# A change to a kernel

A Trainium2 kernel in raw Bass. Each change is traced through the code before it is run; then its result is given, and at the end why.

## The inputs

From the reference program:

~~~python
D_MODEL = 1024
BATCH = 1
SEQ = 1024
DEPTH = 1
GRID_W = 64
CTX_LEN = 256
N_HEADS = 8
N_KV_HEADS = 2
HEAD_DIM = 64
GROUP = N_HEADS // N_KV_HEADS
ATTN_W = N_HEADS * HEAD_DIM
KV_W = N_KV_HEADS * HEAD_DIM
WINDOW = 128
BLOCK = 128
HYENA_W = D_MODEL // 2
HYENA_ORDER = 2
FILTER_BANDS = 16
FILTER_EMB = 1 + 2 * FILTER_BANDS
FILTER_HIDDEN = 64
DECAY_TARGET = 1e-2
FAST_DECAY_PCT = 0.3
SLOW_DECAY_PCT = 1.5
ROPE_BASE = 10000.0
AXIS_ROT = HEAD_DIM // 2
N_EXPERTS = 16
EC_CAPACITY = 2
D_FF = 2048
N_BRANCHES = 2
EPS = 1e-6
NEG = -1e30
OFF_Q = 3 * HYENA_W
OFF_K = OFF_Q + ATTN_W
OFF_V = OFF_K + KV_W
OFF_G = OFF_V + KV_W
IN_W = OFF_G + N_BRANCHES * D_MODEL
kernel_name = 'hybrid_hyena_swa_ec_dit_layer'
~~~

The reference program's inputs, by name, type and shape:

~~~text
x: float32 [1, 1024, 1024]
c: float32 [1, 1024]
ctx: float32 [1, 256, 1024]
c_ctx: float32 [1024]
ada_w: float32 [1, 1024, 6144]
ada_b: float32 [1, 6144]
norm1: float32 [1, 1024]
norm2: float32 [1, 1024]
w_in: float32 [1, 1024, 4352]
conv_w: float32 [1, 3, 1536]
conv_b: float32 [1, 1536]
filt_w1: float32 [1, 33, 64]
filt_b1: float32 [1, 64]
filt_w2: float32 [1, 64, 64]
filt_b2: float32 [1, 64]
filt_w3: float32 [1, 64, 64]
filt_b3: float32 [1, 64]
filt_freq: float32 [1, 64]
filt_out: float32 [1, 64, 2048]
hyena_bias: float32 [1, 2, 512]
q_norm: float32 [1, 64]
k_norm: float32 [1, 64]
attn_sink: float32 [1, 8]
w_branch_a: float32 [1, 512, 1024]
w_branch_b: float32 [1, 512, 1024]
w_out: float32 [1, 1024, 1024]
router: float32 [1, 1024, 16]
w_gate: float32 [1, 16, 1024, 2048]
w_up: float32 [1, 16, 1024, 2048]
w_down: float32 [1, 16, 2048, 1024]
~~~

## The kernel

This version passes the check below. Parts that the changes do not touch are left out, as marked.

~~~python
from contextlib import ExitStack
import numpy as np
import concourse.bass as bass
from concourse import mybir
P = 128
D = 1024
L = 1024
LC = 256
KD = D // P
NT = L // P
NTC = LC // P
NTA = NT + NTC
# ... lines 13 to 31 left out
FH = 64
EPS = 1e-6
TWO_PI = 2.0 * np.pi
PI_HI = 6.28125
PI_LO = TWO_PI - PI_HI
MAGIC = 1.5 * 2.0 ** 23
H2 = 2 * FH
# ... lines 39 to 42 left out
ROT = HD // 2
# ... lines 44 to 51 left out
UW = 256
QKV_UNITS = QKV // UW
HY_UNITS = OFF_Q // UW
G_UNITS = 2 * D // UW
UNITS = QKV_UNITS + HY_UNITS + G_UNITS
FH2 = FF // D
# ... lines 58 to 64 left out
def unit_column(u):
    if u < QKV_UNITS:
        return OFF_Q + u * UW
    if u < QKV_UNITS + HY_UNITS:
        return (u - QKV_UNITS) * UW
    return OFF_G + (u - QKV_UNITS - HY_UNITS) * UW
def shape_constants():
# ... lines 72 to 75 left out
    feat = np.concatenate([t, np.cos((fr * w).astype(f)), -np.sin((fr * w).astype(f))], axis=-1).astype(f)
# ... lines 77 to 86 left out
    dft = np.stack([m for a in angles for m in (np.cos(a), np.sin(a))])
# ... lines 88 to 93 left out
    return {
# ... lines 95 to 97 left out
        "rope_cos": np.cos(ang).astype(f),
        "rope_sin": np.sin(ang).astype(f),
# ... lines 100 to 102 left out
def build(nc, A, out):
    root = ExitStack()
    with root:
# ... lines 106 to 113 left out
        def scope(stack):
            def sb(name, shape, dt=F32):
                return stack.enter_context(nc.sbuf_tensor(name, shape, dt))
            def ps(name, shape, dt=F32):
                return stack.enter_context(nc.psum_tensor(name, shape, dt))
# ... lines 119 to 122 left out
        g["gate_dram"] = nc.dram_tensor("gate_dram", [2 * D, L], F32).ap()
        g["yb_dram"] = nc.dram_tensor("yb_dram", [NH * HD, L], F32).ap()
        g["mb_dram"] = nc.dram_tensor("mb_dram", [D, L // 2], F32).ap()
        g["xn2_dram"] = nc.dram_tensor("xn2_dram", [L, D], F32).ap()
# ... lines 127 to 132 left out
        g["g1row"] = sb("g1row", [P, D])
        g["g2row"] = sb("g2row", [P, D])
        right, filters = ExitStack(), ExitStack()
        g["hid"] = right.enter_context(nc.sbuf_tensor("hid", [H2, L // 2], F32, side="right"))
        with ExitStack() as s12:
            sb12, _ = scope(s12)
            g["qkv"] = sb12("qkv", [P, NTA, QKV])
            g["sil"] = sb12("sil", [P, 2, KD])
            with ExitStack() as s:
                sbh, _ = scope(s)
                with ExitStack() as below:
                    g["ada"] = scope(below)[0]("ada", [P, 2 * D // 512, KD, 512])
                g["h_hi"] = sbh("h_hi", [P, KD, LA], F32R)
                g["h_lo"] = sbh("h_lo", [P, KD, LA], F32R)
                front(g)
            g["tf"] = right.enter_context(nc.sbuf_tensor("dft_in", [P, 10, FC, LQ], F32, side="right"))
            g["decay"] = filters.enter_context(nc.sbuf_tensor("decay_in", [P, NT, HY], F32, side="right"))
            g["fpm"] = filters.enter_context(nc.sbuf_tensor("fpm", [H2, ORD, 2, HY], F32, side="right"))
            attention(g)
            give_back()
        with ExitStack() as s:
            sby, _ = scope(s)
            with ExitStack() as below:
                sbw, _ = scope(below)
                g["wo_hi"], g["wo_lo"] = (sbw(n, [P, KD, D], F32R) for n in ("wo_hi", "wo_lo"))
            g["ya"] = sby("ya", [P, NCH, L])
            with ExitStack() as below:
                sbw, _ = scope(below)
                g["yb"], g["wa"], g["wb"] = (sbw(n, [P, NCH, D]) for n in ("yb_in", "w_a", "w_b"))
            hyena(g, right, filters)
            g["late"] = root.enter_context(nc.sbuf_tensor("late", [P, L], F32, side="right"))
# ... lines 164 to 176 left out
def three(pe, out, a_hi, a_lo, b_hi, b_lo, start, stop):
    pe.matmul(out, a_hi, b_hi, start=start, stop=False)
    pe.matmul(out, a_hi, b_lo, start=False, stop=False)
    return pe.matmul(out, a_lo, b_hi, start=False, stop=stop)
def front(g):
    nc, sem, A = g["nc"], g["sem"], g["A"]
    ident, ones, cols1, cols2, mod = g["ident"], g["ones"], g["cols1"], g["cols2"], g["mod"]
    h_hi, h_lo, sil, qkv = g["h_hi"], g["h_lo"], g["sil"], g["qkv"]
    GROUPS = [(h, k) for h in range(3) for k in range(KD)]
    SECTIONS = 2 * D // 512
    EARLY = 8
    groups = [(u, t, None) for u in range(2) for t in range(NT // 2)]
    groups += [(u, t, None) for u in range(2) for t in range(NT // 2, NT)]
    groups += [(2, t, None) for t in range(NTA)]
# ... lines 191 to 196 left out
    BANKS = 6
    def bank(i):
        return i % 3 if i < EARLY else (i - EARLY) % BANKS
    def user_before(i):
        return max((j + 1 for j in range(i) if bank(j) == bank(i)), default=0)
    with ExitStack() as s:
        sb, ps = g["scope"](s)
        sig = sb("sig", [P, 2 * KD])
        ss, rt, r0, tt = (sb(n, [P, NTA]) for n in ("ss", "rt", "r0", "tt"))
        scale = sb("mod_scale", [P, KD, 2])
        ssq, root, rstd, tmp = (sb(n, [P, NTA, NG]) for n in ("ssq", "q_root", "rstd", "q_tmp"))
        w = sb("w_raw", [P, 2, KD, UW])
        w_hi, w_lo = [sb("w_hi0", [P, KD, UW], F32R)], [sb("w_lo0", [P, KD, UW], F32R)]
        with ExitStack() as below:
            sbb, _ = g["scope"](below)
            w_hi.append(sbb("w_hi1", [P, KD, UW], F32R))
            w_lo.append(sbb("w_lo1", [P, KD, UW], F32R))
# ... lines 214 to 216 left out
            ada2 = sbb("ada_rest", [P, KD, UW])
            acc = sbb("ada_acc", [P, 2, UW])
            wrow = sbb("wrow", [P, NG, HD])
            cos, sin = sbb("cos", [P, NT, ROT]), sbb("sin", [P, NT, ROT])
            xn = sbb("xn", [P, NG, HD])
        x = sb("x_in", [P, NTA, D])
        hf = sb("hf", [P, 3, 512])
        rows1, rows2 = sb("rows1", [80, P]), sb("rows2", [56, P])
        junk = sb("junk", [P, D])[:]
        t1 = work[:, 0:L]
        gs = zs
        diag = work[:, 0:D].rearrange("p (b k n) -> p b k n", b=2, k=4)
        sq = work[:, 0:NG * HD]
        rope = [work[:, NG * ROT * i:NG * ROT * (i + 1)].rearrange("p (h d) -> p h d", d=ROT) for i in range(4)]
        spare = g["qkv"][:].rearrange("p t n -> p (t n)")
        feat, w1 = spare[0:EMB, 0:L], spare[0:EMB, L:L + 2 * H2].rearrange("e (a h) -> e a h", a=2)
        w2, w3 = (spare[0:H2, 6144 + H2 * i:6144 + H2 * i + H2] for i in range(2))
# ... lines 234 to 240 stand in the diff
        pz = ps("p_z", [P, BANKS, 512])
        p_sec, p_x = pz[:, 0:3], pz[:, 3:6]
        rows_in, rows2_in = sem("rows_in"), sem("rows2_in")
        f_zero, f_in = sem("f_zero"), sem("f_in")
        fz_ready, f_step, sin_ready = sem("fz_ready"), sem("f_step"), sem("sin_ready")
        ada_in = [sem(f"ada_in{i}") for i in range(2 * SECTIONS)]
        x_in = [sem(f"x_in{i}") for i in range(NTA // 2)]
        consts = sem("consts")
        rows_t, cols_ready = sem("rows_t"), sem("cols_ready")
        sig_ready, sil_ready = sem("sig_ready"), sem("sil_ready")
        section_done, section_copied, mod_t = sem("section_done"), sem("section_copied"), sem("mod_t")
        mod_ready = sem("mod_ready")
        ss_ready, root_ready, norm_step, xn_ready = sem("ss_ready"), sem("root_ready"), sem("norm_step"), sem("xn_ready")
        x_t, h_f, h_f_act, hi_ready, lo_ready = sem("x_t"), sem("h_f"), sem("h_f_act"), sem("h_hi_ready"), sem("h_lo_ready")
# ... lines 255 to 257 left out
        w_hi_ready, w_lo_ready = sem("w_hi_ready"), sem("w_lo_ready")
        group_done, evacuated = sem("group_done"), sem("evacuated")
        ada2_in, acc_step, acc_ready, sums_done = sem("ada2_in"), sem("acc_step"), sem("acc_ready"), sem("sums_done")
        mod2_ready, diag_ready, g_done, g_copied = sem("mod2_ready"), sem("diag_ready"), sem("g_done"), sem("g_copied")
        small_in, sq_ready, ssq_ready = sem("small_in"), sem("sq_ready"), sem("ssq_ready")
# ... lines 263 to 267 left out
        ADA = 4 * D // UW
# ... lines 269 to 273 left out
        with nc.Block() as block:
            @block.sync
            def _(sp):
# ... lines 277 to 283 left out
                sp.dma_start(rows2[48:56, :], A["hyena_bias"].rearrange("o r (j p) -> (o r j) p", p=P)).then_inc(rows2_in, 16)
                def load_section(i, half):
                    rows = slice(D // 2 * half, D // 2 * half + D // 2)
                    src = A["ada_w"][0][rows, 512 * i:512 * i + 512].rearrange("(k p) n -> p k n", p=P)
                    sp.dma_start(ada[:, i, KD // 2 * half:KD // 2 * half + KD // 2], src).then_inc(ada_in[2 * i + half], 16)
                def load_x(i):
                    src = A["x"][0, 2 * P * i:2 * P * i + 2 * P, :] if 2 * i < NT else A["ctx"][0]
                    sp.dma_start(x[:, 2 * i:2 * i + 2, :], src.rearrange("(t p) d -> p t d", p=P)).then_inc(x_in[i], 16)
                load_section(0, 0)
                load_section(0, 1)
                load_x(0)
# ... lines 295 to 305 stand in the diff
                    if u >= 2:
                        sp.wait_ge(w_lo_ready, u - 1)
                    c = unit_column(u)
# ... lines 309 to 323 stand in the diff
                        if m:
                            sp.wait_ge(acc_ready, m)
                        c = 2 * D + UW * m
                        sp.dma_start(ada2[:], A["ada_w"][0][:, c:c + UW].rearrange("(k p) n -> p k n", p=P))\
                          .then_inc(ada2_in, 16)
                    if QKV_UNITS <= u < QKV_UNITS + HY_UNITS:
                        for c in range(2):
                            i = 2 * (u - QKV_UNITS) + c
                            sp.wait_ge(z_ready, i + 1)
                            sp.dma_start(g["z_dram"][P * i:P * i + P, :], zs[:, i % 2, :]).then_inc(z_stored[i % 2], 16)
# ... lines 334 to 336 left out
            def _(pool):
# ... lines 338 to 342 left out
                pool.memset(spare[0:H2, L:L + 2 * H2], 0.0).then_inc(f_zero, 1)
                pool.memset(spare[0:H2, 6144:6144 + 2 * H2], 0.0).then_inc(f_zero, 1)
            @block.scalar
            def _(act):
# ... lines 347 to 352 left out
                for i, n in enumerate(("filt_b1", "filt_b2", "filt_b3", "filt_freq")):
                    for h in range(2):
                        act.dma_start(vec[FH * h:FH * h + FH, i:i + 1], A[n].rearrange("o h -> h o")).then_inc(f_in, 16)
                for h in range(2):
                    for t, n in ((w2, "filt_w2"), (w3, "filt_w3")):
                        act.dma_start(t[FH * h:FH * h + FH, FH * h:FH * h + FH], A[n][0]).then_inc(f_in, 16)
                def high_part(u):
                    act.wait_ge(w_in[u % 2], 16 * (u // 2 + 1))
                    if u >= 2:
                        act.wait_ge(group_done, last[u - 2])
                    act.activation(w_hi[u % 2][:], w[:, u % 2], ACT.Copy).then_inc(w_hi_ready, 1)
                def evacuate(i):
                    u, c, h = groups[i]
                    act.wait_ge(group_done, i + 1)
                    src = pz[:, bank(i), :]
                    if u < QKV_UNITS:
                        act.activation(qkv[:, c, UW * u:UW * u + UW], src[:, 0:UW], ACT.Copy).then_inc(evacuated, 1)
                    elif u < QKV_UNITS + HY_UNITS:
                        n = 2 * (u - QKV_UNITS) + c
                        if n:
                            act.wait_ge(z_ready, n)
                        act.activation(ub[:, 1 + 512 * h:513 + 512 * h], src, ACT.Copy).then_inc(evacuated, 1)
                    else:
                        n = 2 * (u - QKV_UNITS - HY_UNITS) + c
                        if n < 2 and h == 0:
                            act.wait_ge(z_stored[n % 2], 16 * (NZ // 2))
                        if n >= 2 and h == 0:
                            act.wait_ge(g_stored[n % 2], 16 * (n // 2))
                        act.activation(gs[:, n % 2, 512 * h:512 * h + 512], src, ACT.Sigmoid).then_inc(evacuated, 1)
                        if h == 1:
                            act.wait_ge(evacuated, i + 1)
                            act.dma_start(g["gate_dram"][P * n:P * n + P, :], gs[:, n % 2, :])\
# ... lines 385 to 401 stand in the diff
                    a, n = tokens(h)
                    if i % 2:
                        v = int(h == 2)
                        act.wait_ge(x_t, i + 1)
                        if i >= 3:
                            act.wait_ge(lo_ready, i - 2)
                        act.activation(hf[:, i % 3, :n], p_x[:, i % 3, :n], ACT.Identity, bias=mod[:, k, v:v + 1],
                                       scale=scale[:, k, v:v + 1]).then_inc(h_f_act, 1)
                        act.wait_ge(h_f_act, i // 2 + 1)
# ... lines 411 to 429 stand in the diff
                    if u == QKV_UNITS + 1 and i == first[u]:
                        act.wait_ge(q_step, 1)
                        act.activation(root[:], ssq[:], ACT.Sqrt).then_inc(q_root, 1)
                    evacuate(i)
                for i in range(2):
                    act.wait_ge(g_stored[i], 16 * (NGT // 2))
            @block.vector
            def _(dve):
                dve.wait_ge(rows_t, 1)
                dve.tensor_copy(cols1[:], p_rows[:, 0:80]).then_inc(cols_ready, 1)
                dve.tensor_copy(cols2[:], p_rows[:, 80:136]).then_inc(cols_ready, 1)
                dve.wait_ge(sig_ready, 1)
                dve.wait_ge(cols_ready, 2)
                dve.tensor_tensor(sil[:].rearrange("p s k -> p (s k)"), cols1[:, 64:80], sig[:], ALU.mult)\
                   .then_inc(sil_ready, 1)
                def weights_low(u):
                    dve.wait_ge(w_hi_ready, u + 1)
                    dve.tensor_tensor(w_lo[u % 2][:], w[:, u % 2], w_hi[u % 2][:].bitcast(F32), ALU.subtract)\
                       .then_inc(w_lo_ready, 1)
                def filter_layer(layer):
                    at = 6 * layer
# ... lines 451 to 470 stand in the diff
                def norm_tokens(a, b):
                    for t in range(a, b):
                        dve.tensor_scalar(x[:, t, :], x[:, t, :], r0[:, t:t + 1], None, ALU.mult).then_inc(xn_ready, 1)
                copy_section(0)
# ... lines 475 to 488 stand in the diff
                dve.wait_ge(mod_ready, 2)
                for v in range(2):
                    dve.scalar_tensor_tensor(out=scale[:, :, v], in0=mod[:, 8:16, v], scalar=1.0,
                                             in1=cols1[:, 48:56], op0=ALU.add, op1=ALU.mult).then_inc(mod_ready, 1)
                dve.wait_ge(mod_ready, 4)
                def modulate(i):
                    h, k = GROUPS[i]
                    v, n = int(h == 2), tokens(h)[1]
                    dve.wait_ge(x_t, i + 1)
                    if i >= 3:
                        dve.wait_ge(lo_ready, i - 2)
                    dve.tensor_scalar(hf[:, i % 3, :n], p_x[:, i % 3, :n], scale[:, k, v:v + 1], mod[:, k, v:v + 1],
                                      ALU.mult, ALU.add).then_inc(h_f, 1)
                def low_part(i):
                    h, k = GROUPS[i]
                    a, n = tokens(h)
                    dve.wait_ge(hi_ready, i + 1)
                    dve.tensor_tensor(h_lo[:, k, a:a + n], hf[:, i % 3, :n], h_hi[:, k, a:a + n].bitcast(F32),
                                      ALU.subtract).then_inc(lo_ready, 1)
                for i in range(len(GROUPS)):
                    if i % 2 == 0:
# ... lines 510 to 524 stand in the diff
                        dve.wait_ge(sums_done, m - 1)
                    a = acc[:, m % 2]
                    dve.tensor_scalar(a, ada2[:, 0, :], sil[:, 0, 0:1], None, ALU.mult).then_inc(acc_step, 1)
                    for k in range(1, KD):
                        dve.wait_ge(acc_step, (KD - 1) * m + k)
                        dve.scalar_tensor_tensor(out=a, in0=ada2[:, k, :], scalar=sil[:, 0, k:k + 1], in1=a,
                                                 op0=ALU.mult, op1=ALU.add)\
                           .then_inc(acc_step if k < KD - 1 else acc_ready, 1)
                def head_squares(i):
                    a = 0 if i < NT else NH
                    w_ = (NG - a) * HD
# ... lines 536 to 543 left out
                def norm_heads(i):
# ... lines 545 to 564 left out
                    c = cos[:, i, :].unsqueeze(1).broadcast_to([P, NG, ROT])
                    s_ = sin[:, i, :].unsqueeze(1).broadcast_to([P, NG, ROT])
# ... lines 567 to 585 left out
                        if q >= 2:
                            dve.wait_ge(g_done, q - 1)
                        dve.tensor_tensor(diag[:, q % 2], ident[:].unsqueeze(1).broadcast_to([P, 4, P]),
                                          mod[:, c:c + 4, 0].unsqueeze(2).broadcast_to([P, 4, P]), ALU.mult)\
                           .then_inc(diag_ready, 1)
                        if q:
                            copy_row(q - 1)
                    copy_row(3)
                dve.memset(ub[:], 0.0).then_inc(padded, 1)
                dve.memset(ssq[:], 1.0).then_inc(ssq_ready, 1)
                dve.wait_ge(ssq_ready, 1)
# ... lines 597 to 602 stand in the diff
                    if u == ROWS_AT:
                        gate_rows()
                    if u == QKV_UNITS:
                        dve.wait_ge(small_in, 16 * (NG + 2))
                        dve.wait_ge(evacuated, first[QKV_UNITS])
                        for i in range(NTA):
                            head_squares(i)
                        dve.wait_ge(ssq_ready, NTA + 1)
                        dve.tensor_scalar(ssq[:], ssq[:], 1.0 / HD, EPS, ALU.mult, ALU.add).then_inc(q_step, 1)
                    if u == QKV_UNITS + 1:
                        inverse_root(dve, q_root, q_step, 1, ssq[:], root[:], rstd[:], tmp[:])
                    if QKV_UNITS < u <= QKV_UNITS + NTA:
# ... lines 615 to 635 left out
                    for m in ada_parts(u):
                        ada_part(m)
            @block.tensor
            def _(pe):
                def column_sums(m):
                    pe.wait_ge(acc_ready, m + 1)
                    for c in range(2):
                        mm = pe.matmul(p_mod[:, 2 * m + c:2 * m + c + 1], acc[:, m % 2, P * c:P * c + P], ones[:, 0:1],
                                       start=True, stop=True)
                    mm.then_inc(sums_done, 1)
                def project(i):
# ... lines 647 to 654 stand in the diff
                        pe.wait_ge(evacuated, user_before(i))
                    hi, lo = w_hi[u % 2], w_lo[u % 2]
                    for k in range(KD):
                        if h is None:
                            mm = three(pe, pz[:, bank(i), 0:UW], h_hi[:, k, P * c:P * c + P], h_lo[:, k, P * c:P * c + P],
                                       hi[:, k, :], lo[:, k, :], k == 0, k == KD - 1)
                        else:
                            mm = three(pe, pz[:, bank(i), :], hi[:, k, P * c:P * c + P], lo[:, k, P * c:P * c + P],
                                       h_hi[:, k, 512 * h:512 * h + 512], h_lo[:, k, 512 * h:512 * h + 512],
                                       k == 0, k == KD - 1)
                    mm.then_inc(group_done, 1)
                    if u and i == last[u] - 1:
                        for m in ada_parts(u - 1):
                            column_sums(m)
                    q = i - first[ROWS_AT] - 1
                    if 0 <= q < 4:
                        pe.wait_ge(diag_ready, q + 1)
                        if q:
# ... lines 673 to 678 stand in the diff
                pe.transpose(p_rows[:, 0:80], rows1[:], ident[0:80, 0:80])
                pe.transpose(p_rows[:, 80:136], rows2[:], ident[0:56, 0:56]).then_inc(rows_t, 1)
                def turn_section(s_):
                    pe.wait_ge(section_copied, s_ + 1)
                    for c in range(4 * s_, 4 * s_ + 4):
                        mm = pe.transpose(p_mod[:, 2 * c:2 * c + 2], mod_rows[:, s_, P * (c % 4):P * (c % 4) + P],
                                          ident[0:2, 0:2])
                    return mm
                pe.wait_ge(sil_ready, 1)
                for s_ in range(SECTIONS):
                    if s_ == 2:
                        pe.wait_ge(f_in, 16 * 15)
                        pe.wait_ge(cols_ready, 2)
                        pe.matmul(p_f[:], w1[:, 0, :], feat[:, 0:512], start=True, stop=False)
                        pe.matmul(p_f[:], w1[:, 1, :], feat[:, 512:L], start=False, stop=True).then_inc(fz_ready, 1)
                    if s_ == 3:
                        pe.wait_ge(sin_ready, 1)
                        pe.matmul(p_f[:], w2, hid[:], start=True, stop=True).then_inc(fz_ready, 1)
                        pe.wait_ge(section_copied, 1)
                    for k in range(KD):
                        if k % (KD // 2) == 0:
                            pe.wait_ge(ada_in[2 * s_ + k // (KD // 2)], 16)
                        mm = pe.matmul(p_sec[0:2, s_ % 3, :], sil[:, :, k], ada[:, s_, k, :],
                                       start=k == 0, stop=k == KD - 1)
                    mm.then_inc(section_done, 1)
                    if s_:
# ... lines 705 to 713 stand in the diff
                    pe.wait_ge(xn_ready, tiles[-1] + 1)
# ... lines 715 to 724 stand in the diff
    dve.wait_ge(step, at + 1)
    dve.tensor_tensor(tmp, r, r, ALU.mult).then_inc(step, 1)
    dve.wait_ge(step, at + 2)
    dve.tensor_tensor(tmp, tmp, v, ALU.mult).then_inc(step, 1)
    dve.wait_ge(step, at + 3)
    dve.tensor_scalar(tmp, tmp, -0.5, 1.5, ALU.mult, ALU.add).then_inc(step, 1)
    dve.wait_ge(step, at + 4)
    dve.tensor_tensor(r, r, tmp, ALU.mult).then_inc(step, 1)
    dve.wait_ge(step, at + 5)
def attention(g):
    nc, sem, A = g["nc"], g["sem"], g["A"]
# ... lines 736 to 738 left out
    with ExitStack() as s:
# ... lines 740 to 754 left out
        fout, fpm = sb("fout", [H2, ORD, 2, HY]), g["fpm"]
        p_s = ps("p_s", [P, 2, 1024])
        p_q, p_w, p_c, p_o = (ps(n, [P, 512]) for n in ("p_turned", "p_window", "p_context", "p_o"))
        small_in, masks, mask_step = sem("sink_in"), sem("masks"), sem("mask_step")
# ... lines 759 to 782 left out
        with nc.Block() as block:
            @block.sync
            def _(sp):
                sp.dma_start(nsink[:].rearrange("p k j -> p (k j)"), A["attn_sink"][0, :].partition_broadcast(P))\
                  .then_inc(small_in, 16)
                sp.dma_start(sel[:].rearrange("m j c -> m (j c)"), A["sel"]).then_inc(small_in, 16)
# ... lines 789 to 820 left out
            def _(act):
                def q_high(n, bank):
# ... lines 823 to 825 left out
                    for kv in range(NKV):
                        ins = act.activation(qS[rows(kv), n % 3, kv].rearrange("p j t -> p (j t)"), bank[rows(kv), :],
# ... lines 828 to 884 left out
            def _(dve):
                def q_low(n, bank):
                    dve.wait_ge(qk_hi, q_job(n))
                    for kv in range(NKV):
                        ins = dve.tensor_tensor(qS[rows(1 - kv), n % 3, kv].rearrange("p j t -> p (j t)"), bank[rows(kv), :],
# ... lines 890 to 946 left out
                dve.wait_ge(small_in, 32)
# ... lines 948 to 974 left out
            def _(pe):
                def turn_q(n, bank):
                    for j in range(GRP):
                        mm = pe.transpose(bank[:, P * j:P * j + P], qkv[:, n, P * j:P * j + P], ident[:])
                    mm.then_inc(qk_turned, 1)
                def turn_k(tiles, bank):
                    for i, t in enumerate(tiles):
                        mm = pe.transpose(bank[:, P * i:P * i + P], qkv[:, t, HD * NH:HD * NG], ident[:])
# ... lines 983 to 1088 left out
        mm = pe.matmul(out, table[:, h, P * c:P * c + P], x[:, h], start=first and h == 0, stop=last and h == FC - 1)
    return mm
def spectra(g, KS, ti):
    nc, sem, A = g["nc"], g["sem"], g["A"]
    hid, fpm, decay, tf, ya = g["hid"], g["fpm"], g["decay"], g["tf"], g["ya"]
    SETS = 2 * ORD
    with ExitStack() as s:
# ... lines 1096 to 1113 left out
        with nc.Block() as block:
# ... lines 1115 to 1128 left out
            def _(pe):
                def filters(i):
                    o, ch = i // 2, HC * (i % 2)
                    for q in range(2):
# ... lines 1133 to 1135 left out
                        for h in range(FC):
                            at = 2 * P * q + P * h
                            for half_ in range(2):
                                rows = slice(FH * half_, FH * half_ + FH)
                                b = pj[:, (n + half_) % 4, h].rearrange("p (z n) -> p z n", z=2)
                                mm = pe.matmul(b, hid[rows, at:at + P], fpm[rows, o, :, ch:ch + HC], start=True, stop=True)
# ... lines 1142 to 1234 left out
def convolve(g, KS, ti):
    nc, sem, A = g["nc"], g["sem"], g["A"]
# ... lines 1237 to 1239 left out
    with ExitStack() as s:
# ... lines 1241 to 1249 left out
        staged = g["hid"]
# ... lines 1251 to 1265 left out
        with nc.Block() as block:
# ... lines 1267 to 1298 left out
            def _(pe):
# ... lines 1300 to 1314 left out
                def forward(k):
                    i, c = divmod(k, FC)
                    for odd in range(2):
                        for bank in range(2):
                            n = first_bank("forward", k) + 2 * odd + bank
# ... lines 1320 to 1323 left out
                            for z in range(2):
                                q = 2 * bank + 1 if odd else 2 * (bank ^ z)
# ... lines 1326 to 1379 left out
            def _(act):
# ... lines 1381 to 1387 left out
                def transformed(k):
                    for odd in range(2):
                        for bank in range(2):
                            n = first_bank("forward", k) + 2 * odd + bank
# ... lines 1392 to 1394 left out
                            act.activation(cp[:, odd, bank], pj[:, n % 2], ACT.Copy).then_inc(emptied, 1)
# ... lines 1396 to 1424 left out
            def _(dve):
# ... lines 1426 to 1428 left out
                def spectral(k):
# ... lines 1430 to 1432 left out
                    for odd in range(2):
                        dve.wait_ge(emptied, first_bank("forward", k) + 2 * odd + 2)
                        one, other = (cp[:, odd, bank].rearrange("p (z n) -> p z n", z=2) for bank in range(2))
# ... lines 1436 to 1485 left out
def merge(g):
    nc, sem, A = g["nc"], g["sem"], g["A"]
# ... lines 1488 to 1490 left out
    wo = ring[:, 0:4].rearrange("p s n -> p (s n)").rearrange("p (k n) -> p k n", n=D)
    XB = 2
    with ExitStack() as s:
        sb, ps = g["scope"](s)
        sb("merge_inputs", [P, 3, NCH, D])
        x_new = sb("x_new", [P, XB, D])
        step = sb("m_step", [P, D])
        mb = step[:].rearrange("p (b n) -> p b n", b=2)
        xn = sb("x_normed", [P, 2, D])
# ... lines 1500 to 1502 left out
        junk = g["late"]
        ss, rt, rs, tmp = (sb(n, [P, NT]) for n in ("ss2", "rt2", "rs2", "tmp2"))
# ... lines 1505 to 1538 left out
        with nc.Block() as block:
# ... lines 1540 to 1573 left out
            def _(pe):
                def project(t, n):
                    if t % 4 == 0 and n == 0:
                        pe.wait_ge(mt_lo, KD * (t // 4 + 1))
                    if t == 0:
                        pe.wait_ge(wo_low, NO * (n + 1))
                    if n == 0:
                        pe.wait_ge(read, M + t - 1 if t >= 2 else M - 2 + t)
                    for k in range(KD):
                        at = slice(P * t, P * t + P)
                        mm = three(pe, pj[:, t % 2, n], mT_hi[:, k, at], mT_lo[:, k, at],
                                   wo_hi[:, k, half(n)], wo_lo[:, k, half(n)], k == 0, k == KD - 1)
                    return mm
                pe.wait_ge(g["merge_in"], 48)
                for kind, t in jobs:
# ... lines 1589 to 1596 left out
                    elif kind == "o":
                        if t == 0:
                            project(0, 0)
                            project(1, 0)
                        elif 2 <= t < NT - 1:
                            project(t, 0)
                        mm = project(t, 1)
                    elif kind == "p":
                        mm = project(t, 0)
# ... lines 1606 to 1627 left out
            def _(act):
# ... lines 1629 to 1641 left out
                for t in range(NT):
# ... lines 1643 to 1645 left out
                    act.activation(junk[:], x_new[:, t % XB, :], ACT.Square, accum_out=ss[:, t:t + 1]).then_inc(sq_ready, 1)
                    act.wait_ge(v_step, 6 * t + 1)
                    act.activation(rt[:, t:t + 1], ss[:, t:t + 1], ACT.Sqrt).then_inc(rt_ready, 1)
# ... lines 1649 to 1658 left out
            def _(dve):
# ... lines 1660 to 1693 left out
                def new_rows(t):
# ... lines 1695 to 1704 left out
                    dve.tensor_scalar(ss[:, c], ss[:, c], 1.0 / D, EPS, ALU.mult, ALU.add).then_inc(v_step, 1)
                    inverse_root(dve, rt_ready, v_step, 6 * t + 1, ss[:, c], rt[:, c], rs[:, c], tmp[:, c], t + 1)
# ... lines 1707 to 1745 left out
def load_unit(sp, g, e, i):
    if i < GU:
        c, q = divmod(i, 2 * HU)
        w = g["A"]["w_gate"] if q < HU else g["A"]["w_up"]
        rows, columns = slice(256 * (q % HU), 256 * (q % HU) + 256), slice(D * c, D * c + D)
    else:
        j = i - GU
        w, rows, columns = g["A"]["w_down"], slice(256 * j, 256 * j + 256), slice(0, D)
# ... lines 1754 to 1813 left out
def experts(g):
    nc, sem, A = g["nc"], g["sem"], g["A"]
    ident, A2, mod, g2row = g["ident"], g["A2"], g["mod"], g["g2row"]
    idx, gate, ring, raw_in = g["idx"], g["gate"], g["ring"], g["raw_in"]
    with ExitStack() as s:
# ... lines 1819 to 1830 left out
        p_y = ps("p_y2", [P, D])
        p_t = ps("p_t2", [P, 2, 512])
        hi_ready, lo_ready, unit_done = sem("hi_ready"), sem("lo_ready"), sem("unit_done")
# ... lines 1834 to 1843 left out
        with nc.Block() as block:
            @block.sync
            def _(sp):
                def body(e, first, last):
                    for i in range(EU):
                        if first and i < RAW:
                            continue
                        sp.wait_ge(lo_ready, EU * e + i - RAW + 1)
# ... lines 1852 to 1854 left out
            def _(pool):
# ... lines 1856 to 1867 left out
                def body(e, first, last):
# ... lines 1869 to 1878 left out
                    add(halves, yo[:, 512:D], 1)
# ... lines 1880 to 1883 left out
            def _(act):
# ... lines 1885 to 1889 left out
                def turn_x(e, q, n, bank):
                    act.wait_ge(turn, n + 1)
                    for k in range(4):
                        ins = act.activation(xf[:, q, k, :], p_t[:, bank, P * k:P * k + P], ACT.Identity,
# ... lines 1894 to 1922 left out
            def _(dve):
                def low_part(e, i):
                    dve.wait_ge(hi_ready, EU * e + i + 1)
                    dve.tensor_tensor(r_lo[:, i % PARTS], ring[:, i % RAW], r_hi[:, i % PARTS].bitcast(F32),
                                      ALU.subtract).then_inc(lo_ready, 1)
# ... lines 1928 to 1935 left out
                def body(e, first, last):
                    for i in range(EU):
# ... lines 1938 to 1966 left out
                        if i == EU - 1:
                            dve.wait_ge(gate_ready, e + 1)
                            for h in range(2) if last else (slice(0, D),):
# ... lines 1970 to 1981 left out
            def _(pe):
                def turn_x(e, q, n, bank):
# ... lines 1984 to 1987 left out
                    for k in range(4):
                        mm = pe.transpose(p_t[:, bank, P * k:P * k + P], xe[:, P * (4 * q + k):P * (4 * q + k) + P],
# ... lines 1990 to 1997 left out
                def body(e, first, last):
                    for i in range(EU):
                        pe.wait_ge(lo_ready, EU * e + i + 1)
                        hi, lo = r_hi[:, i % PARTS], r_lo[:, i % PARTS]
                        if i < GU:
# ... lines 2003 to 2010 left out
                            for k in range(2):
                                kk = 2 * (q % HU) + k
                                for h in range(2):
                                    at = slice(D * k + 512 * h, D * k + 512 * h + 512)
                                    mm = three(pe, out[:, h], x_hi[:, kk, :], x_lo[:, kk, :], hi[:, at], lo[:, at],
                                               kk == 0, kk == KD - 1)
                        elif last and i >= EU - 2:
                            h = i - EU + 2
                            if h == 0:
                                pe.wait_ge(turn_lo, turns(e, (i - GU) // 2))
                                pe.wait_ge(lo_ready, EU * e + EU)
                            for k in range(4):
                                kk, slot = FF // P - 4 + k, (EU - 2 + k // 2) % PARTS
                                at = slice(D * (k % 2) + 512 * h, D * (k % 2) + 512 * h + 512)
                                mm = three(pe, p_y[:, 512 * h:512 * h + 512], a_hi[:, kk, :], a_lo[:, kk, :],
                                           r_hi[:, slot, at], r_lo[:, slot, at], False, kk == FF // P - 1)
                        else:
# ... lines 2028 to 2032 left out
                            for k in range(2):
                                kk = 2 * j + k
                                for h in range(2):
                                    at = slice(D * k + 512 * h, D * k + 512 * h + 512)
                                    mm = three(pe, p_y[:, 512 * h:512 * h + 512], a_hi[:, kk, :], a_lo[:, kk, :],
# ... lines 2038 to 2056 left out
def kernel(**inputs):
# ... lines 2058 to 2062 left out
    A = {n[3:]: nc.dram_tensor(n, a.shape, mybir.dt.from_np(a.dtype), kind="ExternalInput").ap()
         for n, a in arrays.items()}
    out = nc.dram_tensor("out_x", (1, L, D), F32, kind="ExternalOutput").ap()
# ... lines 2066 to 2068 left out
~~~

## The check

Each version is built for the chip and then run in the instruction-level simulator with its race detector on. The run must end, and the outputs must be finite and agree with the reference within bounds. A version can fail by a data race, a semaphore race, a deadlock, NaN or inf, wrong values, a read of memory that it has not written, or a refusal by the build. The simulator fills memory that was never written with NaN and refuses most reads of bytes that still belong to an earlier tile.

## Change 1, to the kernel above

~~~diff
--- before.py
+++ after.py
@@ -234,7 +234,9 @@
         vec = spare[0:H2, 6144 + 2 * H2:6144 + 2 * H2 + 4]
         mod_rows = spare[0:2, 3072:3072 + 512 * SECTIONS].rearrange("o (s n) -> o s n", n=512)
         ada = g["ada"]
-        un, kn, hid = spare[0:H2, 5120:5632], spare[0:H2, 5632:6144], g["hid"]
+        un, kn = ([t[0:H2, 0:512] for t in (a, b, b)]
+                  for a, b in ((spare[:, 5120:5632], junk[:, 0:512]), (spare[:, 5632:6144], junk[:, 512:D])))
+        hid = g["hid"]
         p_rows = ps("p_rows", [P, 512])
         p_f = p_g = p_rows
         p_mod = ps("p_mod", [P, 512])
@@ -295,11 +297,10 @@
                 load_section(1, 0)
                 load_section(1, 1)
                 load_x(1)
+                load_section(2, 0)
                 load_x(2)
-                load_section(2, 0)
+                load_section(2, 1)
                 load_x(3)
-                load_section(2, 1)
-                load_x(4)
                 load_section(3, 0)
                 load_section(3, 1)
                 def load(u):
@@ -309,15 +310,18 @@
                     sp.dma_start(w[:, u % 2], A["w_in"][0][:, c:c + UW].rearrange("(k p) n -> p k n", p=P))\
                       .then_inc(w_in[u % 2], 16)
                 load(0)
+                load_x(4)
                 load(1)
                 load(2)
                 sp.wait_ge(lo_ready, len(GROUPS))
                 for i in range(NG):
                     w_ = A["q_norm"] if i < NH else A["k_norm"]
                     sp.dma_start(wrow[:, i, :], w_[0, :].partition_broadcast(P)).then_inc(small_in, 16)
-                sp.dma_start(cos[:], A["rope_cos"].rearrange("(t p) d -> p t d", p=P)).then_inc(small_in, 16)
-                sp.dma_start(sin[:], A["rope_sin"].rearrange("(t p) d -> p t d", p=P)).then_inc(small_in, 16)
                 for u in range(UNITS):
+                    if u == 1:
+                        sp.wait_ge(sin_ready, 3)
+                        for t, n in ((cos, "rope_cos"), (sin, "rope_sin")):
+                            sp.dma_start(t[:], A[n].rearrange("(t p) d -> p t d", p=P)).then_inc(small_in, 16)
                     if 3 <= u + 2 < UNITS:
                         load(u + 2)
                     for m in ada_parts(u):
@@ -385,17 +389,18 @@
                                .then_inc(g_stored[n % 2], 16)
                 def sine(layer):
                     act.wait_ge(f_step, 6 * (layer + 1))
-                    act.activation(hid[:], un, ACT.Sin).then_inc(sin_ready, 1)
-                for t in range(NTA):
+                    act.activation(hid[:], un[layer], ACT.Sin).then_inc(sin_ready, 1)
+                def square(t):
                     act.wait_ge(x_in[t // 2], 16)
                     if t:
                         act.wait_ge(ss_ready, t)
                     act.activation(junk, x[:, t, :], ACT.Square, accum_out=ss[:, t:t + 1]).then_inc(ss_ready, 1)
+                for t in range(NT):
+                    square(t)
                     if t == 5:
                         sine(0)
                 act.wait_ge(norm_step, 1)
-                act.activation(rt[:], ss[:], ACT.Sqrt).then_inc(root_ready, 1)
-                sine(1)
+                act.activation(rt[:, 0:NT], ss[:, 0:NT], ACT.Sqrt).then_inc(root_ready, 1)
                 high_part(0)
                 act.wait_ge(mod_ready, 4)
                 for i, (h, k) in enumerate(GROUPS):
@@ -411,19 +416,26 @@
                     else:
                         act.wait_ge(h_f, i // 2 + 1)
                     act.activation(h_hi[:, k, a:a + n], hf[:, i % 3, :n], ACT.Copy).then_inc(hi_ready, 1)
-                    if i == 10:
-                        sine(2)
-                    if i == 11:
+                    if i in (4, 6):
+                        square(NT + (i == 6))
+                    if i == 9:
                         act.wait_ge(x_t, KD)
                         high_part(1)
-                    if i >= KD + 3 and i % 2:
-                        evacuate((i - KD - 3) // 2)
-                for i in range((len(GROUPS) - KD - 2) // 2, EARLY):
-                    evacuate(i)
+                    if i == 10:
+                        act.wait_ge(norm_step, 7)
+                        act.activation(rt[:, NT:], ss[:, NT:], ACT.Sqrt).then_inc(root_ready, 1)
+                        evacuate(0)
+                    if i == 11:
+                        evacuate(1)
+                        evacuate(2)
+                    if i >= 13 and i % 2 and (i - 7) // 2 < EARLY:
+                        evacuate((i - 7) // 2)
                 act.wait_ge(padded, 1)
                 for i in range(EARLY, len(groups)):
                     if i == last[0]:
                         high_part(2)
+                    if i in (EARLY + 2, EARLY + 6):
+                        sine(1 + (i == EARLY + 6))
                     u = groups[i][0]
                     if u >= 2 and i == first[u] and u + 1 < UNITS:
                         high_part(u + 1)
@@ -451,20 +463,20 @@
                     dve.wait_ge(fz_ready, layer + 1)
                     if layer:
                         dve.wait_ge(sin_ready, layer)
-                    dve.tensor_scalar(un, p_f[:], vec[:, layer:layer + 1], vec[:, 3:4], ALU.add, ALU.mult)\
+                    dve.tensor_scalar(un[layer], p_f[:], vec[:, layer:layer + 1], vec[:, 3:4], ALU.add, ALU.mult)\
                        .then_inc(f_step, 1)
                     dve.wait_ge(f_step, at + 1)
-                    dve.tensor_scalar(kn, un, 1.0 / TWO_PI, MAGIC, ALU.mult, ALU.add).then_inc(f_step, 1)
+                    dve.tensor_scalar(kn[layer], un[layer], 1.0 / TWO_PI, MAGIC, ALU.mult, ALU.add).then_inc(f_step, 1)
                     dve.wait_ge(f_step, at + 2)
-                    dve.tensor_scalar(kn, kn, -MAGIC, None, ALU.add).then_inc(f_step, 1)
+                    dve.tensor_scalar(kn[layer], kn[layer], -MAGIC, None, ALU.add).then_inc(f_step, 1)
                     dve.wait_ge(f_step, at + 3)
-                    dve.scalar_tensor_tensor(out=un, in0=kn, scalar=-PI_HI, in1=un, op0=ALU.mult, op1=ALU.add)\
+                    dve.scalar_tensor_tensor(out=un[layer], in0=kn[layer], scalar=-PI_HI, in1=un[layer], op0=ALU.mult, op1=ALU.add)\
                        .then_inc(f_step, 1)
                     dve.wait_ge(f_step, at + 4)
-                    dve.scalar_tensor_tensor(out=un, in0=kn, scalar=-PI_LO, in1=un, op0=ALU.mult, op1=ALU.add)\
+                    dve.scalar_tensor_tensor(out=un[layer], in0=kn[layer], scalar=-PI_LO, in1=un[layer], op0=ALU.mult, op1=ALU.add)\
                        .then_inc(f_step, 1)
                     dve.wait_ge(f_step, at + 5)
-                    dve.tensor_scalar(un, un, 3.1415925, -3.1415925, ALU.min, ALU.max).then_inc(f_step, 1)
+                    dve.tensor_scalar(un[layer], un[layer], 3.1415925, -3.1415925, ALU.min, ALU.max).then_inc(f_step, 1)
                 def copy_section(s_):
                     dve.wait_ge(section_done, s_ + 1)
                     dve.tensor_copy(mod_rows[:, s_, :], p_sec[0:2, s_ % 3, :]).then_inc(section_copied, 1)
@@ -475,14 +487,15 @@
                 copy_section(1)
                 dve.wait_ge(f_in, 16 * 15)
                 filter_layer(0)
-                filter_layer(1)
                 copy_section(2)
-                dve.wait_ge(ss_ready, NTA)
-                dve.tensor_scalar(ss[:], ss[:], 1.0 / D, EPS, ALU.mult, ALU.add).then_inc(norm_step, 1)
-                inverse_root(dve, root_ready, norm_step, 1, ss[:], rt[:], r0[:], tt[:])
+                def mean_squares(a, b):
+                    dve.wait_ge(ss_ready, b)
+                    dve.tensor_scalar(ss[:, a:b], ss[:, a:b], 1.0 / D, EPS, ALU.mult, ALU.add).then_inc(norm_step, 1)
+                mean_squares(0, NT)
+                inverse_root(dve, root_ready, norm_step, 1, ss[:, 0:NT], rt[:, 0:NT], r0[:, 0:NT], tt[:, 0:NT])
                 norm_tokens(0, 5)
                 copy_section(3)
-                norm_tokens(5, 7)
+                norm_tokens(5, NT)
                 dve.wait_ge(mod_t, 1)
                 for v in range(2):
                     dve.tensor_tensor(mod[:, 0:16, v], p_mod[:, v:32:2], cols1[:, 0:16], ALU.add).then_inc(mod_ready, 1)
@@ -510,15 +523,17 @@
                         modulate(i)
                     if i:
                         low_part(i - 1)
-                    if i == 2:
-                        norm_tokens(7, NTA)
-                    if i == 6:
+                    if i == 1:
                         weights_low(0)
-                    if i == 8:
-                        filter_layer(2)
-                    if i == 12:
+                    if i == 9:
+                        mean_squares(NT, NTA)
+                    if i == 10:
                         weights_low(1)
+                    if i == 11:
+                        inverse_root(dve, root_ready, norm_step, 7, ss[:, NT:], rt[:, NT:], r0[:, NT:], tt[:, NT:], 2)
+                        norm_tokens(NT, NTA)
                 low_part(len(GROUPS) - 1)
+                filter_layer(1)
                 def ada_part(m):
                     dve.wait_ge(ada2_in, 16 * (m + 1))
                     if m >= 2:
@@ -597,6 +612,8 @@
                 for u in range(UNITS):
                     if 2 <= u + 1 < UNITS:
                         weights_low(u + 1)
+                    if u == 1:
+                        filter_layer(2)
                     if not QKV_UNITS <= u < GATES:
                         for m in ada_parts(u):
                             ada_part(m)
@@ -647,8 +664,6 @@
                     u, c, h = groups[i]
                     if i in (first[u], EARLY + first[u]):
                         pe.wait_ge(w_lo_ready, u + 1)
-                    if i == 0:
-                        pe.wait_ge(lo_ready, KD)
                     if i == EARLY:
                         pe.wait_ge(lo_ready, len(GROUPS))
                     if user_before(i):
@@ -673,6 +688,15 @@
                             pe.wait_ge(g_copied, q)
                         pe.matmul(p_g[:], ones[:], diag[:, q % 2].rearrange("p k n -> p (k n)"), start=True, stop=True)\
                           .then_inc(g_done, 1)
+                def first_three(k):
+                    pe.wait_ge(lo_ready, k + 1)
+                    if k == 0:
+                        pe.wait_ge(w_lo_ready, 1)
+                    for c in range(3):
+                        mm = three(pe, pz[:, bank(c), 0:UW], h_hi[:, k, P * c:P * c + P], h_lo[:, k, P * c:P * c + P],
+                                   w_hi[0][:, k, :], w_lo[0][:, k, :], k == 0, k == KD - 1)
+                        if k == KD - 1:
+                            mm.then_inc(group_done, 1)
                 pe.wait_ge(consts, 3)
                 pe.wait_ge(rows_in, 80)
                 pe.wait_ge(rows2_in, 48)
@@ -705,9 +729,6 @@
                         turn_section(s_ - 1)
                 turn_section(SECTIONS - 1).then_inc(mod_t, 1)
                 for i, (h, k) in enumerate(GROUPS):
-                    if i == 6:
-                        pe.wait_ge(sin_ready, 2)
-                        pe.matmul(p_f[:], w3, hid[:], start=True, stop=True).then_inc(fz_ready, 1)
                     if i >= 3:
                         pe.wait_ge(h_f_act if (i - 3) % 2 else h_f, (i - 3) // 2 + 1)
                     tiles = range(4 * h, min(4 * h + 4, NTA))
@@ -715,10 +736,15 @@
                     for n, t in enumerate(tiles):
                         mm = pe.transpose(p_x[:, i % 3, P * n:P * n + P], x[:, t, P * k:P * k + P], ident[:])
                     mm.then_inc(x_t, 1)
-                    if i > KD and i % 2:
-                        project((i - KD - 1) // 2)
+                    if 3 <= i < 3 + KD:
+                        first_three(i - 3)
+                    if i >= 12 and i % 2 == 0 and (i - 6) // 2 < EARLY:
+                        project((i - 6) // 2)
                 for i in range(EARLY, len(groups)):
                     project(i)
+                    if i == EARLY + 4:
+                        pe.wait_ge(sin_ready, 2)
+                        pe.matmul(p_f[:], w3, hid[:], start=True, stop=True).then_inc(fz_ready, 1)
 def inverse_root(dve, act_root, step, at, v, root, r, tmp, roots=1):
     dve.wait_ge(act_root, roots)
     dve.reciprocal(r, root).then_inc(step, 1)
~~~

### Trace

1. Hunks in order.
- `un`, `kn` become lists of three; layers 1 and 2 live in `junk[:, 0:512]` and `junk[:, 512:D]`.
- SP: x and ada loads reordered; `load_x(4)` follows `load(0)`; cos and sin move to u == 1 behind `sin_ready` 3.
- ACT: `square(8)`, `square(9)` move into groups 4 and 6; a second Sqrt at group 10; `high_part(1)` at 9; evacuations 0..7 rescheduled; `sine(1)`, `sine(2)` at groups 10 and 14 of the late loop.
- DVE: `filter_layer` indexes the lists; `mean_squares` is split; `weights_low` moves to i = 1 and 10; layer 1 follows the last `low_part`, layer 2 comes at u == 1.
- PE: `first_three` accumulates projections 0..2 in banks 0..2 k by k; projections 3..7 follow at i = 12..20; the w3 matmul follows `project(12)`.

2. Lists. `for a, b in (...)` with `(a, b, b)` over the (spare, junk) pairs gives un = [spare 5120:5632, junk low, junk low] and kn = [spare 5632:6144, junk high, junk high]. Each is [128, 512], matching `p_f[:]` and `hid[:]`. The operands start at partition 0, so the `scalar_tensor_tensor` has both SBUF inputs in one quadrant.

3. Do filter operands in `spare` (qkv) survive until the later layers? A qkv row is 768 wide. w3 is 6272..6399, which is tile 8, columns 128..255; vec is 6400..6403, tile 8, columns 256..259. Groups for u = 0, 1 use `range(NT // 2)` and `range(NT // 2, NT)`, so tiles 0..7 only; u = 2 writes columns 512..767. Neither w3 nor vec is hit. w2 is consumed at s_ == 3. feat, w1 and mod_rows are read by PE before the first `group_done`, which `evacuate(0)` waits on. The old un/kn at layer 0 end with `sine(0)`, whose `sin_ready` 1 PE waits on before the first `group_done`.

4. `junk` lifetime. ACT's last square is group 6. DVE has waited `ss_ready` 10 in `mean_squares(NT, NTA)` before `filter_layer(1)` writes junk. Layer 2 overwrites only after `dve.wait_ge(sin_ready, layer)` = 2, so sine(1) has finished reading.

5. Do tensors of the closed `below` stack share bytes with junk? x starts where w_hi1 did: x 40960 B, hf 6144, rows 512 + 512, so junk covers 48128..52224. Below: w_hi1 and w_lo1 end at 16384; three lines are left out; then ada2 8192, acc 2048, wrow 2560, cos 1024, sin 1024, xn 2560. `wrow` is loaded after `lo_ready` 24, before layers 1 and 2, so it must end by 48128: the hidden lines may hold at most 18944 B. Visible uses need about 1026 floats of ub, 2048 of zs and 1280 of work, near 17.4 KB; wrow would then end near 46.6 KB and sin would straddle 48128. That fits the moved cos/sin wait, though the exact sizes are not printed. Cos and sin wait for `sin_ready` 3, past the last junk read. xn belongs to the later head normalisation on DVE, after layer 2 on the same queue; it starts at u > QKV_UNITS, when DVE has waited on `small_in`, posted behind that `sin_ready` wait.

6. x under w_hi1/w_lo1: 16384 B are tiles 0..3. `high_part(1)` waits `x_t` 8, all of h = 0's transposes; `weights_low(1)` waits `w_hi_ready` 2 behind it. Ordered.

7. Norm counts. `mean_squares(0, NT)` gives norm_step 1; `inverse_root` at 1 adds five, to 6; the second mean gives 7. ACT waits exactly 7, raises root_ready to 2, and DVE at i = 11 waits `roots` 2 with at = 7. Is ACT able to reach it? At group 10 it needs h_f 6 from DVE's `modulate(10)`; DVE has passed i = 9, whose ss_ready 10 came from ACT groups 4 and 6. DVE's i = 10 needs w_hi_ready 2 from ACT group 9. No circle. The two halves write `ss`, `rt`, `r0` columns 0..7 and 8..9 separately. Tiles 8, 9 are needed by PE at i = 16 (`xn_ready` 10), and DVE provides them at i = 11.

8. `first_three`. At PE i = 3, k = 0: lo_ready 1 and w_lo_ready 1; DVE makes both at i = 1, needing only group 0 and `high_part(0)`, which precedes ACT's groups. Middle, k = 4 at i = 7: lo_ready 5, from DVE i = 5. Last, k = 7 at i = 10: lo_ready 8, from DVE i = 8, whose modulate needs x_t 9. Good. Banks 0..2 held `p_sec`; the earlier `turn_section(3)` waits `section_copied` 4, so all copies are out. The three open groups sit in three banks, so, as the Trainium skill's PSUM page says, one start flag does not clear another's bits; the interleaved transposes go to banks 3..5. Each c increments `group_done` at k = 7, reaching 3.

9. Removed `lo_ready, KD` wait: `project(3)` follows `first_three(7)` on PE, which already waited 8.

10. Projections 3..7 at i = 12, 14, 16, 18, 20; i = 22 gives 8 and is excluded. Evacuations: 0 at ACT 10, 1 and 2 at 11, 3..7 at 13..21. project(3) needs evacuated 1, project(6) needs 4 (ACT 13, fed by PE 12), project(7) needs 5 (ACT 15, fed by PE 14). Every number appears once, none lags. project(4) needs w_lo_ready 2, from DVE i = 10. project(11) enters bank 3 only after lo_ready 24.

11. Filter chain against the late loop. p_f holds layer 1's sum from s_ == 3 until DVE reads it after `low_part(23)`; the next write of that bank is the w3 matmul behind `sin_ready` 2. ACT waits padded, set by DVE after layer 1, which needs no sine(1). ACT evacuates 8, 9, then sine(1) on f_step 12. PE projects 8..12 with evacuated needs 7, 8, 6, 0, 0, then waits sin_ready 2. DVE at u = 1 first runs `weights_low(2)`, needing `high_part(2)`. If `last[0]` is 12, as the group list implies, ACT does it on group_done 12. Then layer 2 waits fz_ready 3, and sine(2) at ACT 14 waits f_step 18. hid is overwritten only after fz_ready showed its reader complete.

12. Does SP's `sin_ready` 3 wait at u == 1 starve anyone? load(2) is already issued and u = 0's ada parts come earlier. load(3) is first needed by `high_part(3)` at ACT group 16, after sine(2). Closed. `small_in` still reaches 16·(NG + 2) before DVE's u = 3 wait.

13. p_g shares p_f's bank. PE waits `diag_ready`, produced in `gate_rows`, which DVE reaches after layer 2 in the same or a later u. ROWS_AT is not printed; gate rows need the late ada sums, so the w3 matmul comes first.

14. No fault follows from the printed lines. The riskiest access is the filter scratch in `junk` beside the overlaid cos/sin, closed by `sp.wait_ge(sin_ready, 3)`; the residual doubt is the unprinted sizes under `wrow`. The forecast is that the version will pass.

Verdict before the run: it passes the check (chance of passing: 86 in 100).

### Result

The version passed the check.

## Why change 1 passed

A near version failed with a data race:

~~~text
RaceCondition: Single-core race (core 0)
WRITE(sin) without proper synchronization with prior op WRITE(junk) which is DVE instruction #83, but this WRITE is only synchronized with DVE instructions through #77. The current op is SDMA packets on HWDGE queue of SP (qSPDynamicHW) engines 0,1,2,3,4,5,6,7,8,9,10,11,12,13,14,15 (#35 on engine 0).
[cut]
~~~

From that version to this one:

~~~diff
--- before.py
+++ after.py
@@ -318,7 +318,9 @@
                     w_ = A["q_norm"] if i < NH else A["k_norm"]
                     sp.dma_start(wrow[:, i, :], w_[0, :].partition_broadcast(P)).then_inc(small_in, 16)
-                sp.dma_start(cos[:], A["rope_cos"].rearrange("(t p) d -> p t d", p=P)).then_inc(small_in, 16)
-                sp.dma_start(sin[:], A["rope_sin"].rearrange("(t p) d -> p t d", p=P)).then_inc(small_in, 16)
                 for u in range(UNITS):
+                    if u == 1:
+                        sp.wait_ge(sin_ready, 3)
+                        for t, n in ((cos, "rope_cos"), (sin, "rope_sin")):
+                            sp.dma_start(t[:], A[n].rearrange("(t p) d -> p t d", p=P)).then_inc(small_in, 16)
                     if 3 <= u + 2 < UNITS:
                         load(u + 2)
~~~

The weakest place is the scratch for filter layers 1 and 2, which now sits in `junk`. The stack below closes before `x` and `junk` are placed, so `sin` shares bytes with `junk`. The near version's message confirms this by pairing WRITE(sin) with WRITE(junk).

There the `cos` and `sin` loads followed only `sp.wait_ge(lo_ready, len(GROUPS))`. That covers DVE through the last `low_part`, likely #77. `filter_layer(1)` comes right after it and issues six instructions, so #83 is likely its closing clamp of `un[1]`, in `junk[:, 0:512]`. Nothing ordered that write before SP's DMA.

The passing version puts `sp.wait_ge(sin_ready, 3)` before both loads. The third increment comes from `sine(2)`, which waits `f_step` 18, the last DVE write of layer 2, and completes after reading `un[2]`. All scratch writes and reads are then over. The wait starves nobody: `load(2)` is already issued, and `load(3)` is first needed by `high_part(3)` at group 16, after `sine(2)`.

In the kernel before the change the early loads were safe because un and kn lay in `spare`; `junk` held only the squares, finished before normalisation and so before `lo_ready` 24. The rule comes from the code and the message: with no barrier between, a DMA into bytes shared with another engine's earlier access needs a wait covering the last such access.

On a chip. No chip run of this version is shown, and a pass in the simulator leaves that open.

The trace in hindsight. The forecast was right. Step 5 decided it: it placed `junk` at 48128..52224, put the end of `wrow` near 46.6 KB, and let `sin` straddle 48128, with the `sin_ready` 3 wait as the closing line. Those offsets rested partly on sizes in left-out lines; the near run's message, which names `sin` against `junk`, settles that these two overlap. It does not print the exact offsets. Step 11's `last[0]` of 12 and step 13's place of `ROWS_AT` also leaned on unprinted lines; the pass shows no race or deadlock there in the simulator.

To carry over. When scratch moves into a buffer that shares bytes with tensors of a closed stack, list every DMA into those tensors and check that its wait covers the scratch's last write and last read, not just the milestone that sufficed for the old use.
